# A change to a kernel

A Trainium2 kernel in raw Bass. Each change is traced through the code before it is run; then its result is given, and at the end why.

## The inputs

From the reference program:

~~~python
D_MODEL = 2048
BATCH = 1
SEQ = 256
DEPTH = 2
D_MIX = D_MODEL
D_POOL = D_MIX // 2
POOL_WINDOWS = (2, 4, 8, 16)
N_POOL_GROUPS = len(POOL_WINDOWS)
POOL_C = D_POOL // N_POOL_GROUPS
N_HEADS = 8
NOPE_DIM = 128
ROPE_DIM = 64
V_DIM = 128
D_ATT = N_HEADS * V_DIM
Q_LORA = D_MODEL // 4
KV_LORA = D_MODEL // 4
ROPE_THETA = 10000.0
Q_BLOCK = 128
D_IN = D_POOL + Q_LORA + KV_LORA + ROPE_DIM
D_FF = 5632
CONV_W = 3
PLE_DIM = 256
EPS = 1e-6
kernel_name = 'hybrid_pool_mla_convffn_ple'
_drawn_inputs = setup_inputs
def setup_inputs(seed: int = 0) -> dict:
    key = jax.random.key(seed)
    ks = jax.random.split(key, 24)
    f32 = jnp.float32
    def nrm(k, shape, fan_in):
        return jax.random.normal(k, shape, f32) * (fan_in ** -0.5)
    def gain(k, shape):
        return 1.0 + 0.02 * jax.random.normal(k, shape, f32)
    return {
        'x': jax.random.normal(ks[0], (BATCH, SEQ, D_MODEL), f32),
        'p': jax.random.normal(ks[1], (DEPTH, BATCH, SEQ, PLE_DIM), f32),
        'positions': jnp.broadcast_to(jnp.arange(SEQ, dtype=jnp.int32), (BATCH, SEQ)),
        'norm_mix_g': gain(ks[2], (DEPTH, D_MODEL)),
        'w_in': nrm(ks[3], (DEPTH, D_MODEL, D_IN), D_MODEL),
        'pool_w': nrm(ks[4], (DEPTH, N_POOL_GROUPS, POOL_C, POOL_C), POOL_C),
        'pool_scale': gain(ks[5], (DEPTH, D_POOL)),
        'q_norm_g': gain(ks[6], (DEPTH, Q_LORA)),
        'w_uq': nrm(ks[7], (DEPTH, Q_LORA, N_HEADS * (NOPE_DIM + ROPE_DIM)), Q_LORA),
        'kv_norm_g': gain(ks[8], (DEPTH, KV_LORA)),
        'w_ukv': nrm(ks[9], (DEPTH, KV_LORA, N_HEADS * (NOPE_DIM + V_DIM)), KV_LORA),
        'w_out': nrm(ks[10], (DEPTH, D_MIX, D_MODEL), D_MIX),
        'norm_ffn_g': gain(ks[11], (DEPTH, D_MODEL)),
        'w_up': nrm(ks[12], (DEPTH, D_MODEL, 2 * D_FF), D_MODEL),
        'conv_w': nrm(ks[13], (DEPTH, CONV_W, D_FF), CONV_W),
        'conv_b': 0.01 * jax.random.normal(ks[14], (DEPTH, D_FF), f32),
        'w_down': nrm(ks[15], (DEPTH, D_FF, D_MODEL), D_FF),
        'norm_ple_g': gain(ks[16], (DEPTH, D_MODEL)),
        'w_ple': nrm(ks[17], (DEPTH, PLE_DIM, D_MODEL), PLE_DIM),
        'w_ple_gate': nrm(ks[18], (DEPTH, D_MODEL, D_MODEL), D_MODEL),
        'final_norm_g': gain(ks[19], (D_MODEL,)),
    }
def setup_inputs(seed=0):
    import zlib
    import numpy as np
    out = dict(_drawn_inputs(seed))
    spreads = {}
    factors = {'norm_mix_g': 3.844,
     'pool_scale': 3.944,
     'q_norm_g': 8.0,
     'kv_norm_g': 8.0,
     'norm_ffn_g': 3.499,
     'conv_b': 8.0,
     'norm_ple_g': 8.0,
     'final_norm_g': 2.917}
    for name, (base, spread) in spreads.items():
        noise = np.random.default_rng([zlib.crc32(name.encode()), seed]).standard_normal(out[name].shape)
        drawn = base * np.exp(spread * noise) if base else spread * noise
        out[name] = __import__('jax').numpy.asarray(drawn.astype(out[name].dtype))
    for name, factor in factors.items():
        out[name] = (out[name] * factor).astype(out[name].dtype)
    return out
~~~

## The kernel

This version passes the check below. Parts that the changes do not touch are left out, as marked.

~~~python
from contextlib import ExitStack
import numpy as np
import concourse.bass as bass
from concourse import mybir
P = 128
F32 = mybir.dt.float32
F32R = mybir.dt.float32r
I32 = mybir.dt.int32
ACT = mybir.ActivationFunctionType
ALU = mybir.AluOpType
POOL_WINDOWS = (2, 4, 8, 16)
HEADS, NOPE, ROPE, VDIM = 8, 128, 64, 128
THETA = 10000.0
EPS = 1e-6
# ... lines 15 to 21 stand in the diff
DVE_REDUCED = 18
BLK = 512
T_BANKS = 4
def layer_plan(d_model, d_ff):
    n_blk = d_model // BLK
    units = d_ff // BLK
    kt = d_model // P
    per_block = kt // 4
    c, chunk = 0, {}
    for name, n in (("cq", per_block), ("ckv", per_block), ("kr", 1), ("pool", 2 * per_block), ("uq", 3),
                    ("ukv", 4), ("poolw", 2), ("out", n_blk * per_block), ("ffn", units * 3 * per_block),
# ... lines 33 to 36 left out
    for name, n in (("cq", 1), ("ckv", 1), ("kr", 1), ("pool", 2), ("qrope", 1), ("qnope", 2), ("knope", 2),
                    ("v", 2), ("poolw", 2), ("out", n_blk), ("ffn", units * (2 + n_blk)), ("ple", 2 * n_blk)):
# ... lines 39 to 54 left out
    for i in range(2):
        last[block["poolw"] + i] = 2 * (chunk["poolw"] + i)
# ... lines 57 to 76 left out
def build(nc, x, p, positions, norm_mix_g, w_in, pool_w, pool_scale, q_norm_g, w_uq, kv_norm_g, w_ukv,
          w_out, norm_ffn_g, w_up, conv_w, conv_b, w_down, norm_ple_g, w_ple, w_ple_gate, final_norm_g, out):
    L, D, _ = w_in.shape
    S = x.shape[1]
# ... lines 81 to 84 left out
    TT = S // P
    plan = layer_plan(D, D_FF)
    N_BLK, UNITS, KT = plan["n_blk"], plan["units"], plan["kt"]
    CH, BL, JB = plan["chunk"], plan["block"], plan["job"]
    CHUNKS, BLOCKS, JOBS = plan["chunks"], plan["blocks"], plan["jobs"]
    LKT = LORA // P
# ... lines 91 to 93 left out
    assert CHUNKS % RAW_SLOTS == 0 and 2 * CHUNKS % HALF_SLOTS == 0 and 12 % RAW_SLOTS == 0
# ... lines 95 to 97 left out
    G_MIX, G_FFN, G_PLE = 0, KT, 2 * KT
    POOL_S = 3 * KT
# ... lines 100 to 103 left out
    G_KV = G_Q + LKT
    N_PRM = G_KV + LKT
    ROWS_G = 3 * KT + PKT
    with ExitStack() as ctx:
        def sb(name, shape, dt=F32, scope=ctx):
            return scope.enter_context(nc.sbuf_tensor(name, shape, dt))
        def sem(name):
            return ctx.enter_context(nc.semaphore(name))
        raw = sb("raw", [P, RAW_SLOTS, CHUNK])
        w_hi = sb("w_hi", [P, HALF_SLOTS, HALF], F32R)
        w_lo = sb("w_lo", [P, HALF_SLOTS, HALF], F32R)
        xa = (sb("xa_hi", [P, KT, S], F32R), sb("xa_lo", [P, KT, S], F32R))
        xb = (sb("xb_hi", [P, KT, S], F32R), sb("xb_lo", [P, KT, S], F32R))
        h = sb("h", [P, TT, D])
        ident = sb("ident", [P, P])
        mask = sb("mask", [P, 2 * P])
        band_hi = sb("band_hi", [P, len(POOL_WINDOWS), 3 * P], F32R)
        band_lo = sb("band_lo", [P, len(POOL_WINDOWS), 16], F32R)
# ... lines 122 to 128 stand in the diff
        rstd = {n: sb(f"rstd_{n}", [P, TT]) for n in ("mix", "q", "kv", "ffn", "ple", "final")}
        part = sb("part", [P, TT, 2])
        mean = sb("mean", [P, TT])
        consts = sb("consts", [P, 5, TT])
        C_D, C_LORA, C_EPS, C_POWER, C_HALF = range(5)
        mx = sb("mx", [P, 2, TT])
        nmx = sb("nmx", [P, 2, TT])
        psums = sb("psums", [P, 2, TT])
        prec = sb("prec", [P, 2, TT])
        with ExitStack() as scope:
            rows_g = sb("rows_g", [ROWS_G, L, P], scope=scope)
            rows_c = [sb(f"rows_c{i}", [2 * FKT, L, P], scope=scope) for i in range(2)]
# ... lines 141 to 145 left out
            ang = sb("ang", [P, TT, ROPE // 2], scope=scope)
            turns = sb("turns", [P, 2, TT, ROPE // 2], scope=scope)
            red = sb("red", [P, 2, TT, ROPE // 2], scope=scope)
            table_word = sb("table_word", [P, 1], scope=scope)
            sq_x = sb("sq_x", [P, TT, N_BLK - 1, BLK], scope=scope)
        with ExitStack() as scope:
            with ExitStack() as early:
                lat = sb("lat", [P, 2, TT, BLK], scope=early)
                kr_tok = sb("kr_tok", [P, TT, P], scope=early)
# ... lines 155 to 169 stand in the diff
            gate_tok = sb("gate_tok", [P, TT, BLK], scope=scope)
            up_tok = sb("up_tok", [P, TT, BLK], scope=scope)
            conv = sb("conv", [P, 4, S], scope=scope)
            sig = sb("sig", [P, 4, S], scope=scope)
# ... lines 174 to 180 stand in the diff
        with ExitStack() as scope:
            fin_g = sb("fin_g", [P, D], scope=scope)
        acc = [ctx.enter_context(nc.psum_tensor(f"acc{i}", [P, 2, BLK], F32)) for i in range(2)]
        tps = ctx.enter_context(nc.psum_tensor("tps", [P, T_BANKS, BLK], F32))
        raw_landed = [sem(f"raw_landed{i}") for i in range(RAW_SLOTS)]
        slot_seen = sem("slot_seen")
        scores_seen = sem("scores_seen")
        hi_done = sem("hi_done")
        lo_done = sem("lo_done")
        w_used = sem("w_used")
# ... lines 191 to 206 left out
        prm_ready = sem("prm_ready")
# ... lines 208 to 219 left out
        upool_hi = sem("upool_hi")
# ... lines 221 to 238 left out
        g_hi = sem("g_hi")
        g_lo = sem("g_lo")
# ... lines 241 to 246 left out
        HJ = KT // 2
        def half_of(m):
            return m % HALF_SLOTS
        def block_ready(eng, l, b, v=None):
            base = l * (2 * CHUNKS) if v is None else l * (2 * CHUNKS) + v * 24
            eng.wait_ge(w_used, base + (HALF_SLOTS + LAST[b] + 1))
        def scalar_of(col):
            return prm[:, col:col + 1]
        block = ctx.enter_context(nc.Block())
        @block.sync
        def _(sp):
            def load(l, c, pieces):
                slot = c % RAW_SLOTS
                sp.wait_ge(lo_done, 2 * CHUNKS * l + 2 * c + 2)
                sp.sem_inc(slot_seen, 1)
                src, width, shape = pieces
                dst = raw[:, slot, 0:width]
                if shape is not None:
                    dst = dst.rearrange("p (a b) -> p a b", b=shape)
                sp.dma_start(dst, src).then_inc(raw_landed[slot], 16)
            def rows(w, l, k0, nk, cols, n):
                view = w.rearrange("l (k p) n -> l p k n", p=P)
                return view[bass.ds(l, 1), :, bass.ds(k0, nk), bass.ds(cols, n)].rearrange("l p k n -> p (l k) n")
            def square(w, l, k4, col):
                return rows(w, l, 4 * k4, 4, col, BLK), CHUNK, BLK
            def heads_cols(w, l, width, k0, nk, c0, n):
                view = w.rearrange("l (p k) (h c) -> l p (k h) c", k=LKT, c=width)
                return view[bass.ds(l, 1), :, HEADS * k0:HEADS * (k0 + nk), c0:c0 + n].rearrange(
                    "l p k n -> p (l k) n")
            for i, g in enumerate((norm_mix_g, norm_ffn_g, norm_ple_g)):
                sp.dma_start(rows_g[KT * i:KT * (i + 1)], g.rearrange("l (k p) -> k l p", p=P)).then_inc(
# ... lines 278 to 280 left out
            with sp.Fori(0, L) as l:
                c = CH["cq"]
                for col in (D_POOL, D_POOL + LORA):
                    for k in range(KT // 4):
                        load(l, c, square(w_in, l, k, col))
                        c += 1
                load(l, c, (rows(w_in, l, 0, KT, D_POOL + 2 * LORA, ROPE), KT * ROPE, ROPE))
                c += 1
                for col in (0, BLK):
                    for k in range(KT // 4):
# ... lines 291 to 300 left out
                for i in range(2):
                    src = pool_w[bass.ds(l, 1), 2 * i:2 * i + 2].rearrange("l g (k p) n -> p (l g k) n", p=P)
# ... lines 303 to 308 left out
                def gate_up(l, u, c):
                    for col in (0, D_FF):
                        for k in range(KT // 4):
# ... lines 312 to 314 left out
                def load_at(l, c, u12, pieces):
                    slot = c % RAW_SLOTS
                    sp.wait_ge(lo_done, 2 * CHUNKS * l + 2 * u12 + 2 * c + 2)
                    sp.sem_inc(slot_seen, 1)
# ... lines 319 to 322 left out
                with sp.Fori(1, UNITS) as u:
                    u12 = (u - 1) * 12
                    n = c
                    for col in (0, D_FF):
                        for k in range(KT // 4):
# ... lines 328 to 332 left out
                c += 12 * (UNITS - 1)
                for j in range(N_BLK):
                    load(l, c, (rows(w_down, l, 4 * (UNITS - 1), 4, j * BLK, BLK), CHUNK, BLK))
                    c += 1
                for i in range(2):
                    load(l, c, (rows(w_ple, l, 0, 2, i * 2 * BLK, 2 * BLK), CHUNK, 2 * BLK))
                    c += 1
                    for j in (2 * i, 2 * i + 1):
                        for k in range(KT // 4):
                            load(l, c, square(w_ple_gate, l, k, j * BLK))
                            c += 1
                assert c == CHUNKS
            for c in range(AHEAD // 2):
                sp.wait_ge(lo_done, 2 * CHUNKS * L + 2 * c + 2)
                sp.sem_inc(raw_landed[c % RAW_SLOTS], 16)
# ... lines 348 to 353 left out
        def _(pool):
            n = [0]
            def step(ins):
                n[0] += 1
                ins.then_inc(pool_setup, 1)
            def after():
                pool.wait_ge(pool_setup, n[0])
            step(pool.memset(ident[:, :], 0.0))
            step(pool.memset(mask[:, :], 0.0))
            for i, value in enumerate((1.0 / D, 1.0 / LORA, EPS, -0.5, 0.5)):
                step(pool.memset(consts[:, i, :], value))
            step(pool.iota(inv_cnt[:, :], [[1, 16]], base=1, channel_multiplier=0,
                           allow_small_or_imprecise_dtypes=True))
            after()
            step(pool.affine_select(out=ident[:, :], in_=ident[:, :], compare_op=ALU.not_equal, fill=1.0,
                                    base=0, pattern=[[-1, P]], channel_multiplier=1))
            step(pool.affine_select(out=mask[:, P:2 * P], in_=mask[:, P:2 * P], compare_op=ALU.is_ge,
                                    fill=MASKED, base=0, pattern=[[-1, P]], channel_multiplier=1))
# ... lines 372 to 376 left out
            for i in range(ROPE // 2):
                f = np.float32(1.0) / np.power(np.float32(THETA), np.float32(2 * i) / np.float32(ROPE))
                step(pool.memset(inv_freq[:, i:i + 1], float(f)))
# ... lines 380 to 390 left out
            for g, w in enumerate(POOL_WINDOWS):
                step(pool.memset(band[:, g, :], 1.0 / w))
            after()
            pool.wait_ge(dve_setup, 1)
            for g, w in enumerate(POOL_WINDOWS):
                step(pool.tensor_copy(band[:, g, 0:w], inv_cnt[:, 0:w]))
            after()
            for g, w in enumerate(POOL_WINDOWS):
                for c0, cn in ((0, 2 * P), (2 * P, P)):
                    b = band[:, g, c0:c0 + cn]
                    step(pool.affine_select(out=b, in_=b, compare_op=ALU.is_ge, fill=0.0, base=0,
                                            pattern=[[1, cn]], channel_multiplier=-1))
                    after()
                    step(pool.affine_select(out=b, in_=b, compare_op=ALU.is_ge, fill=0.0, base=w - 1,
                                            pattern=[[-1, cn]], channel_multiplier=1))
            after()
            for g in range(len(POOL_WINDOWS)):
                for c0 in (0, 2 * P):
                    step(pool.tensor_tensor(band[:, g, c0:c0 + P], band[:, g, c0:c0 + P], ident[:, :],
                                            ALU.subtract))
            after()
            step(pool.tensor_copy(band_hi[:, :, :], band[:, :, :]))
            after()
            step(pool.tensor_tensor(band_lo[:, :, :], band[:, :, 0:16], band_hi[:, :, 0:16].bitcast(F32),
                                    ALU.subtract))
            assert n[0] == POOL_SETUP
            pool.wait_ge(x_sq, steps)
            def factor(done, src, dst, n_terms, step0, halved=False):
# ... lines 419 to 430 left out
                ins = pool.tensor_tensor(dst[:, :], mean[:, :], consts[:, C_POWER, :], ALU.pow)
                if halved:
                    ins.then_inc(rstd_step, 1)
                    pool.wait_ge(rstd_step, step0 + k + 3)
                    ins = pool.tensor_tensor(dst[:, :], dst[:, :], consts[:, C_HALF, :], ALU.mult)
# ... lines 436 to 438 left out
            pool.sem_inc(rstd_done, 1)
            with pool.Fori(0, L) as l:
                pool.wait_ge(sq_done, TT * (3 * N_BLK * l + 2))
                factor(5 * l + 0, sumsq[:, :, :], rstd["mix"], C_D, STEPS * l)
                pool.wait_ge(sq_lat_done, 2 * TT * l + TT)
                factor(5 * l + 1, sumsq_lat[:, 0, :], rstd["q"], C_LORA, STEPS * l + 4)
                pool.wait_ge(sq_lat_done, 2 * TT * l + 2 * TT)
                factor(5 * l + 2, sumsq_lat[:, 1, :], rstd["kv"], C_LORA, STEPS * l + 6)
                pool.wait_ge(sq_done, TT * (3 * N_BLK * l + N_BLK + 2))
                factor(5 * l + 3, sumsq[:, :, :], rstd["ffn"], C_D, STEPS * l + 8)
# ... lines 449 to 454 stand in the diff
            pool.dma_start(fin_g[:, :], final_norm_g.rearrange("(o n) -> o n", o=1).broadcast_to([P, D])).then_inc(
                fin_landed, 16)
            pool.wait_ge(sq_done, TT * (3 * N_BLK * L + 2))
            factor(5 * L, sumsq[:, :, :], rstd["final"], C_D, STEPS * L)
        @block.scalar
        def _(act):
            copy = nc.scalar.activation
            x_v = x.rearrange("o (t p) n -> p (o t) n", p=P)
            def load_x(j):
# ... lines 464 to 469 left out
            for c0, g in ((G_Q, q_norm_g), (G_KV, kv_norm_g)):
                act.dma_start(prm_all[:, 0:L, c0:c0 + LKT], g.rearrange("l (p k) -> p l k", k=LKT)).then_inc(
# ... lines 472 to 474 left out
            def split(l, m):
                c = m // 2
                act.wait_ge(raw_landed[c % RAW_SLOTS], l * (CHUNKS // RAW_SLOTS * 16) + (c // RAW_SLOTS * 16 + 16))
                act.wait_ge(w_used, l * (2 * CHUNKS) + m + 1)
                copy(w_hi[:, half_of(m), :], raw[:, c % RAW_SLOTS, (m % 2) * HALF:(m % 2 + 1) * HALF],
# ... lines 480 to 483 left out
            act.sem_inc(sq_done, TT)
# ... lines 485 to 496 left out
            def squares(l, j, number):
                act.wait_ge(h_ready, 3 * N_BLK * l + N_BLK + number)
                for t in range(TT):
                    act.wait_ge(sq_done, TT * (3 * N_BLK * l + number) + t + 1)
                    copy(sq_h[:, t, :], h[:, t, j * BLK:(j + 1) * BLK], ACT.Square,
# ... lines 502 to 504 left out
            with act.Fori(0, L) as l:
                act.wait_ge(prm_ready, l + 1)
                mix_job = lambda i: gained(l, JB["mix"] + i, xa, 2 * i, G_MIX + 2 * i, hT_hi)
# ... lines 508 to 553 left out
                def pooled(i):
                    b = BL["pool"] + i
                    block_ready(act, l, b)
                    for t in range(TT):
                        copy(up_[0][:, t, :], acc[b % 2][:, t, :], ACT.Copy,
                             scale=rstd["mix"][:, t:t + 1]).then_inc(upool_hi, 1)
# ... lines 560 to 572 left out
                def qk(b, kt, number=None):
                    if number is None:
# ... lines 575 to 577 left out
                    for k in range(2):
                        whole(l, b, k, xa[0][:, kt + 2 * k:kt + 2 * k + 2, :].rearrange("p a b -> p (a b)"), qk_hi)
# ... lines 580 to 602 left out
                def pool_rows(n):
                    b = BL["poolw"] + n
# ... lines 605 to 635 left out
                def out_job(j):
                    for i in (2 * j, 2 * j + 1):
                        norm_job(JB["ffn_norm"], i, xa, G_FFN)
# ... lines 639 to 650 left out
                def split_u(l, v, m):
                    c = m // 2
                    act.wait_ge(raw_landed[c % RAW_SLOTS],
                                l * (CHUNKS // RAW_SLOTS * 16) + v * (12 // RAW_SLOTS * 16)
                                + (c // RAW_SLOTS * 16 + 16))
                    act.wait_ge(w_used, l * (2 * CHUNKS) + v * 24 + (m + 1))
                    copy(w_hi[:, half_of(m), :], raw[:, c % RAW_SLOTS, (m % 2) * HALF:(m % 2 + 1) * HALF],
                         ACT.Copy).then_inc(hi_done, 1)
                def unit(l, u, v, with_down):
                    m0 = 2 * CH["ffn"] + (16 if with_down else 0)
# ... lines 661 to 671 left out
                    if with_down:
                        go(0, 2)
                        at_block(-1)
                        act.wait_ge(g_done, UNITS * l + u)
                        copy(gt[0][:, :, :], conv[:, :, :], ACT.Copy).then_inc(g_hi, 1)
# ... lines 677 to 681 left out
                    act.wait_ge(conv_done, UNITS * l + u + 1)
                    copy(sig[:, :, :], conv[:, :, :], ACT.Tanh, scale=0.5).then_inc(tanh_done, 1)
# ... lines 684 to 688 left out
                with act.Fori(1, UNITS) as u:
                    unit(l, u, u - 1, True)
                act.wait_ge(g_done, UNITS * l + UNITS)
                copy(xa[0][:, 0:4, :], conv[:, :, :], ACT.Copy).then_inc(g_hi, 1)
                d0 = 2 * (CHUNKS - plan["n_blk"] * 4 - 2 - N_BLK)
# ... lines 694 to 742 left out
                steps(l, e0 + 32, e0 + 34)
                gate_tanh(3)
            squares(L, N_BLK - 1, 0)
        @block.vector
        def _(dve):
            n = [0]
            def step(ins):
                n[0] += 1
                ins.then_inc(dve_setup, 1)
# ... lines 752 to 758 stand in the diff
            step(dve.reciprocal(inv_cnt[:, :], inv_cnt[:, :]))
            for i in range(2):
                step(dve.memset(krt[i][ROPE:P, 0, :].bitcast(F32), 0.0))
                step(dve.memset(krt[i][0:ROPE, 1, :].bitcast(F32), 0.0))
            dve.wait_ge(pos_landed, 16)
            step(dve.tensor_copy(pos_f[:, :], pos_i[:, :]))
            after()
            dve.wait_ge(pool_setup, 10 + ROPE // 2)
            for t in range(TT):
                step(dve.tensor_scalar(ang[:, t, :], inv_freq[:, :], pos_f[:, t:t + 1], None, ALU.mult))
            after()
            for i in range(2):
                step(dve.tensor_scalar(turns[:, i], ang[:, :, :], float(1.0 / (2.0 * np.pi)), 0.25 * i, ALU.mult,
# ... lines 772 to 774 left out
            step(dve.tensor_scalar(turns[:, :], turns[:, :], magic, None, ALU.add))
            after()
            step(dve.tensor_scalar(turns[:, :], turns[:, :], magic, None, ALU.subtract))
            after()
            parts = [6.28125]
            parts.append(float(np.float32(np.float64(2 * np.pi - parts[0]) // 2.0 ** -20 * 2.0 ** -20)))
            parts.append(float(np.float32(2 * np.pi - parts[0] - parts[1])))
            for i in range(2):
                step(dve.scalar_tensor_tensor(red[:, i], turns[:, i], -parts[0], ang[:, :, :], ALU.mult, ALU.add))
            after()
            for c in parts[1:]:
                step(dve.scalar_tensor_tensor(red[:, :], turns[:, :], -c, red[:, :], ALU.mult, ALU.add))
                after()
            step(dve.tensor_scalar(red[:, 1], red[:, 1], float(np.pi / 2), None, ALU.add))
# ... lines 789 to 802 stand in the diff
                    base = l * (2 * CHUNKS)
                else:
                    base = l * (2 * CHUNKS) + v * 24
                dve.wait_ge(hi_done, base + (m + 1))
                dve.wait_ge(w_used, base + (m + 1))
                dve.tensor_tensor(w_lo[:, half_of(m), :], raw[:, c % RAW_SLOTS, (m % 2) * HALF:(m % 2 + 1) * HALF],
                                  w_hi[:, half_of(m), :].bitcast(F32), ALU.subtract).then_inc(lo_done, 1)
            def steps(l, a, b):
                for m in range(a, b):
                    split(l, m + AHEAD)
            split(0, 0)
            split(0, 1)
            def lo(dst, src, hi, gain=None):
                if gain is None:
                    return dve.tensor_tensor(dst, src, hi.bitcast(F32), ALU.subtract)
                return dve.scalar_tensor_tensor(dst, src, gain, hi.bitcast(F32), ALU.mult, ALU.subtract)
            def gained(l, job, dst, kt, gain, hi_sem, value):
                dve.wait_ge(hi_sem, value)
                for i in range(2):
                    ins = lo(dst[1][:, kt + i, :], tps[:, job % T_BANKS, i * S:(i + 1) * S], dst[0][:, kt + i, :],
                             scalar_of(gain + i))
                ins.then_inc(t_done, 1)
            with dve.Fori(0, L) as l:
                dve.wait_ge(prm_ready, l + 1)
                mix_job = lambda i: gained(l, JB["mix"] + i, xa, 2 * i, G_MIX + 2 * i, hT_hi, 3 * HJ * l + i + 1)
# ... lines 828 to 857 left out
                dve.tensor_tensor(o1, o1, kr_tmp[:, 0], ALU.subtract)
# ... lines 859 to 864 left out
                lo(krt[1][0:ROPE, 0, :], bank[0:ROPE], krt[0][0:ROPE, 0, :])
                lo(krt[1][ROPE:P, 1, :], bank[ROPE:P], krt[0][ROPE:P, 1, :]).then_inc(t_done, 1)
# ... lines 867 to 869 left out
                def pooled(i):
                    b = BL["pool"] + i
                    for t in range(TT):
                        dve.wait_ge(upool_hi, 2 * TT * l + TT * i + t + 1)
                        lo(up_[1][:, t, :], acc[b % 2][:, t, :], up_[0][:, t, :],
                           rstd["mix"][:, t:t + 1]).then_inc(acc_free[b % 2], 1)
                def diffs(i):
                    for k in range(2):
# ... lines 878 to 881 left out
                        lo(two(xb[1]), tps[:, job % T_BANKS, :], two(xb[0])).then_inc(t_done, 1)
# ... lines 883 to 890 left out
                for t in range(TT):
                    q = acc[b % 2][:, t, :].rearrange("p (h c) -> p h c", c=ROPE)
                    o = qr_tok[:, t, :].rearrange("p (h c) -> p h c", c=ROPE)
                    tmp = [qr_tmp[:, i, :].rearrange("p (h c) -> p h c", c=half) for i in range(2)]
# ... lines 895 to 902 left out
                    dve.tensor_tensor(o1, o1, tmp[0], ALU.subtract).then_inc(qr_step, 1)
# ... lines 904 to 907 left out
                def qk(b, kt, number):
                    for k in range(2):
                        dve.wait_ge(qk_hi, 8 * l + number + k + 1)
                        two = lambda x: x[:, kt + 2 * k:kt + 2 * k + 2, :].rearrange("p a b -> p (a b)")
                        lo(two(xa[1]), acc[b % 2][:, k, :], two(xa[0])).then_inc(acc_free[b % 2], 1)
# ... lines 913 to 920 left out
                for i in range(2):
# ... lines 922 to 924 left out
                    lo(two(qrt[1]), tps[:, job % T_BANKS, :], two(qrt[0])).then_inc(t_done, 1)
                steps(l, 44, 46)
                for i in range(2):
                    b = BL["v"] + i
                    for t in range(TT):
                        dve.wait_ge(v_hi, 4 * l + 2 * i + t + 1)
                        lo(v[1][:, t, i * BLK:(i + 1) * BLK], acc[b % 2][:, t, :],
                           v[0][:, t, i * BLK:(i + 1) * BLK]).then_inc(acc_free[b % 2], 1)
                steps(l, 46, 48)
                def pool_rows(n):
                    b = BL["poolw"] + n
                    for i in range(4):
# ... lines 937 to 939 left out
                        ins = lo(xb[1][:, kt, :], acc[b % 2][:, i // 2, (i % 2) * S:(i % 2 + 1) * S],
# ... lines 941 to 943 left out
                for i in range(HEADS + 2):
                    k = i % 2
                    if i < HEADS:
                        bank = tps[:, JS[i] % T_BANKS]
                        dve.wait_ge(t_ready, JOBS * l + JS[i] + 1)
                        dve.sem_inc(scores_seen, 1)
# ... lines 950 to 959 left out
                    if i >= 2:
                        dve.wait_ge(y_hi, HEADS * l + i - 1)
                        lo(xb[1][:, PKT + i - 2, :], tps[:, JY[i - 2] % T_BANKS, 0:S],
                           xb[0][:, PKT + i - 2, :]).then_inc(t_done, 1)
                    if 1 <= i <= HEADS:
                        dve.wait_ge(pt_hi, HEADS * l + i)
                        lo(pt[1][:, :], tps[:, JT[i - 1] % T_BANKS, 0:3 * P], pt[0][:, :]).then_inc(t_done, 1)
# ... lines 967 to 980 left out
                def add_block(l, b, j, v, finished):
# ... lines 982 to 985 left out
                    if finished:
                        dve.wait_ge(acc_free[b % 2], BLOCKS * l + 2 * (b // 2 + 2))
                        dve.sem_inc(h_ready, 1)
                def out_job(j):
                    for i in (2 * j, 2 * j + 1):
                        gained(l, JB["ffn_norm"] + i, xa, 2 * i, G_FFN + 2 * i, hT_hi, 3 * HJ * l + HJ + i + 1)
# ... lines 992 to 1007 left out
                def unit(l, u, vv, with_down):
                    m0 = 2 * CH["ffn"] + (16 if with_down else 0)
                    b0 = BL["ffn"] + (2 if with_down else 0)
                    j0 = JB["ffn"] + (4 if with_down else 0)
                    c0 = 8 * UNITS * l + 8 * u
# ... lines 1013 to 1017 left out
                    def tap(t, ft):
                        return prm[:, bass.ds(4 * u + (TAP[t] + ft), 1)]
                    def gate_t(ft):
                        return tps[:, (j0 + ft // 2) % T_BANKS, (ft % 2) * S:(ft % 2 + 1) * S]
                    if with_down:
                        go(0, 2)
                        dve.wait_ge(g_hi, UNITS * l + u)
                        lo(gt[1][:, :, :], conv[:, :, :], gt[0][:, :, :]).then_inc(g_lo, 1)
                    go(2, 11)
                    for ft in range(4):
                        if ft % 2 == 0:
                            job_ready(ft // 2)
                        dve.tensor_scalar(conv[:, ft, :], gate_t(ft), tap(2, ft),
                                          prm[:, bass.ds(4 * u + (BIAS + ft), 1)], ALU.mult,
                                          ALU.add).then_inc(conv_step, 1)
                    for ft in range(4):
                        dve.wait_ge(conv_step, c0 + (ft + 1))
                        dve.scalar_tensor_tensor(conv[:, ft, 1:S], gate_t(ft)[:, 0:S - 1], tap(1, ft), conv[:, ft, 1:S],
                                                 ALU.mult, ALU.add).then_inc(conv_step, 1)
                    for ft in range(4):
                        dve.wait_ge(conv_step, c0 + (4 + ft + 1))
                        ins = dve.scalar_tensor_tensor(conv[:, ft, 2:S], gate_t(ft)[:, 0:S - 2], tap(0, ft),
                                                       conv[:, ft, 2:S], ALU.mult, ALU.add)
# ... lines 1041 to 1043 left out
                    dve.sem_inc(conv_done, 1)
                    go(11, 14)
                    dve.wait_ge(tanh_done, UNITS * l + u + 1)
                    dve.scalar_tensor_tensor(conv[:, :, :], sig[:, :, :], 1.0, conv[:, :, :], ALU.add,
                                             ALU.mult).then_inc(silu_done, 1)
                    go(14, 16)
                    def gated():
                        dve.wait_ge(silu_done, UNITS * l + u + 1)
                        for k in range(2):
                            job_ready(2 + k)
                            two = conv[:, 2 * k:2 * k + 2, :].rearrange("p a b -> p (a b)")
# ... lines 1055 to 1057 left out
                        dve.sem_inc(g_done, 1)
                    if with_down:
                        go(16, 19)
                        add_block(l, b0 + 2, 0, vv, False)
                        gated()
                        go(19, 21)
                        add_block(l, b0 + 3, 1, vv, False)
                        go(21, 23)
                        add_block(l, b0 + 4, 2, vv, False)
                        go(23, 24)
                        add_block(l, b0 + 5, 3, vv, False)
                    else:
                        gated()
# ... lines 1071 to 1078 stand in the diff
                def ple_job(j):
                    for i in (2 * j, 2 * j + 1):
                        gained(l, JB["ple_norm"] + i, xb, 2 * i, G_PLE + 2 * i, hT_hi, 3 * HJ * l + 2 * HJ + i + 1)
                steps(l, d0, d0 + 1)
                dve.wait_ge(p_hi, l + 1)
                two = lambda x: x[:, :, :].rearrange("p a b -> p (a b)")
                lo(two(ppt[1]), tps[:, JB["p"] % T_BANKS, :], two(ppt[0])).then_inc(t_done, 1)
                steps(l, d0 + 1, d0 + 2)
                for j in range(N_BLK):
                    add_block(l, bd + j, j, None, True)
# ... lines 1089 to 1091 left out
                def gate(j):
# ... lines 1093 to 1101 left out
                                                 ALU.mult).then_inc(ple_step, 1)
                    for t in range(TT):
                        hb = h[:, t, j * BLK:(j + 1) * BLK]
                        dve.wait_ge(ple_step, TT * N_BLK * l + TT * j + t + 1)
                        ins = dve.scalar_tensor_tensor(hb, sg[:, j % 2, t, :], 0.5, hb, ALU.mult, ALU.add)
                    ins.then_inc(h_ready, 1)
                steps(l, e0 + 2, e0 + 12)
                gate(0)
                steps(l, e0 + 12, e0 + 20)
                gate(1)
# ... lines 1112 to 1118 stand in the diff
            dve.wait_ge(rstd_done, 5 * L + 2)
            dve.wait_ge(h_ready, 3 * N_BLK * L + N_BLK)
            for j in range(N_BLK):
                for t in range(TT):
                    hb = h[:, t, j * BLK:(j + 1) * BLK]
                    dve.scalar_tensor_tensor(hb, hb, rstd["final"][:, t:t + 1], fin_g[:, j * BLK:(j + 1) * BLK],
                                             ALU.mult, ALU.mult).then_inc(fin_done, 1)
        @block.tensor
        def _(pe):
            pe.sem_inc(w_used, HALF_SLOTS)
            pe.wait_ge(rows_landed, 16 * 4)
            pe.wait_ge(pool_setup, 9)
            for l in range(L):
                pe.transpose(tps[:, l, 0:ROWS_G], rows_g[:, l, :], ident[0:ROWS_G, 0:ROWS_G])
            pe.wait_ge(conv_landed, 16 * 3)
            for l in range(L):
                pe.transpose(tps[:, l, TAP[0]:TAP[2]], rows_c[0][:, l, :], ident[0:2 * FKT, 0:2 * FKT])
                pe.transpose(tps[:, l, TAP[2]:G_Q], rows_c[1][:, l, :], ident[0:2 * FKT, 0:2 * FKT]).then_inc(prm_t, 1)
            def three(dst, a_hi, a_lo, b_hi, b_lo, first, last):
                pe.matmul(dst, a_hi, b_hi, start=first, stop=False)
# ... lines 1139 to 1146 stand in the diff
                if v is None:
                    pe.wait_ge(acc_free[b % 2], BLOCKS * l + 2 * (b // 2 + 1))
                else:
                    pe.wait_ge(acc_free[b % 2], BLOCKS * l + (2 + N_BLK) * v + 2 * (b // 2 + 1))
            def square_half(l, m, b, x, kt, first, last, v=None):
                hi, lo = halves(l, m, v)
                if first:
                    free_acc(l, b, v)
                for k in range(2):
                    cols = slice(k * BLK, (k + 1) * BLK)
                    for t in range(TT):
                        tok = slice(t * P, (t + 1) * P)
                        ins = three(acc[b % 2][:, t, :], x[0][:, kt + k, tok], x[1][:, kt + k, tok], hi[:, cols],
                                    lo[:, cols], first and k == 0, last and k == 1)
                ins.then_inc(w_used, 1)
            def square_halves(l, m, b, x, a, z, v=None):
                for i in range(a, z):
                    square_half(l, m + i, b, x, 2 * i, i == 0, i == KT // 2 - 1, v)
            def new_job(l, job, v=None):
                pe.wait_ge(t_done, JOBS * l + (job + 1) if v is None else JOBS * l + 4 * v + (job + 1))
# ... lines 1167 to 1169 left out
            def block_split(l, b, v=None):
                if v is None:
# ... lines 1172 to 1182 left out
            with pe.Fori(0, L) as l:
# ... lines 1184 to 1189 left out
                for i in range(4):
                    jobs_split(l, JB["mix"] + 2 * i + 1)
                    square_halves(l, m, b, xa, 2 * i, 2 * i + 2)
# ... lines 1193 to 1198 left out
                square_halves(l, m, b, xa, 0, 4)
                def turn_lat(i, job):
                    pe.wait_ge(lat_norm, 2 * l + i + 1)
                    for k in range(2):
                        turn(l, job + k, lambda t, n: lat[:, i, t, :].rearrange("p (f k) -> p f k", k=LKT)[
                            :, :, 2 * k + n])
                turn_lat(0, JB["cq"])
                square_halves(l, m, b, xa, 4, 8)
                m, b = 2 * CH["kr"], BL["kr"]
                hi, lo = halves(l, m)
                free_acc(l, b)
                for t in range(TT):
                    tok = slice(t * P, (t + 1) * P)
                    for k in range(KT):
                        cols = slice(k * ROPE, (k + 1) * ROPE)
                        ins = three(acc[b % 2][:, t, 0:ROPE], xa[0][:, k, tok], xa[1][:, k, tok], hi[:, cols],
                                    lo[:, cols], k == 0, k == KT - 1)
                ins.then_inc(w_used, 2)
                m, b = 2 * CH["pool"], BL["pool"]
                square_halves(l, m, b, xa, 0, 2)
                pe.wait_ge(kr_step, 3 * l + 3)
                bank = new_job(l, JB["kr"])
                for t in range(TT):
                    ins = pe.transpose(bank[:, t * P:(t + 1) * P], kr_tok[:, t, :], ident[:, :])
                ins.then_inc(t_ready, 1)
                turn_lat(1, JB["ckv"])
                square_halves(l, m, b, xa, 2, 8)
                def diffs(i):
# ... lines 1227 to 1229 left out
                    for k in range(2):
# ... lines 1231 to 1233 left out
                        for n in range(2):
                            f = slice((2 * k + n) * P, (2 * k + n + 1) * P)
                            d = bank[:, n * S:(n + 1) * S]
                            pe.matmul(d, up_[0][:, 0, f], band_hi[:, g, 0:S], start=True, stop=False)
                            pe.matmul(d, up_[1][:, 0, f], band_hi[:, g, 0:S], start=False, stop=False)
                            pe.matmul(d[:, 0:16], up_[0][:, 0, f], band_lo[:, g, :], start=False, stop=False)
                            pe.matmul(d[:, P:S], up_[0][:, 1, f], band_hi[:, g, S:S + P], start=False, stop=False)
                            ins = pe.matmul(d[:, P:S], up_[1][:, 1, f], band_hi[:, g, S:S + P], start=False,
# ... lines 1242 to 1244 left out
                square_halves(l, m, b, xa, 0, 2)
                diffs(0)
                square_halves(l, m, b, xa, 2, 8)
                m, b = 2 * CH["uq"], BL["qrope"]
                jobs_split(l, JB["cq"] + 1)
                free_acc(l, b)
                for i in range(2):
                    hi, lo = halves(l, m + i)
                    for k in range(2):
                        cols = slice(k * BLK, (k + 1) * BLK)
                        for t in range(TT):
                            tok = slice(t * P, (t + 1) * P)
                            kt = 2 * i + k
                            ins = three(acc[b % 2][:, t, :], xb[0][:, LAT_Q + kt, tok], xb[1][:, LAT_Q + kt, tok],
                                        hi[:, cols], lo[:, cols], kt == 0, kt == LKT - 1)
                    ins.then_inc(w_used, 1)
                def by_feature(m, b, lat_t):
                    parts = []
                    for n in range(2):
                        free_acc(l, b + n)
                        for i in range(2):
                            for k in range(LKT):
                                if n == 0 and i == 0:
                                    parts.append(halves(l, m + k))
                                hi, lo = parts[k]
                                for bank in range(2):
# ... lines 1271 to 1273 left out
                                    ins = three(dst, hi[:, cols], lo[:, cols], xb[0][:, lat_t + k, :],
# ... lines 1275 to 1286 left out
                for i in range(2):
                    turn(l, JB["qrope"] + i, lambda t, n: qr_tok[:, t, (2 * i + n) * P:(2 * i + n + 1) * P])
                m, b = m + LKT, BL["v"]
                parts = []
                for n in range(2):
                    free_acc(l, b + n)
                    for k in range(LKT):
                        if n == 0:
                            parts.append(halves(l, m + k))
                        hi, lo = parts[k]
                        cols = slice(n * BLK, (n + 1) * BLK)
                        for t in range(TT):
                            tok = slice(t * P, (t + 1) * P)
                            ins = three(acc[(b + n) % 2][:, t, :], xb[0][:, LAT_KV + k, tok],
                                        xb[1][:, LAT_KV + k, tok], hi[:, cols], lo[:, cols], k == 0, k == LKT - 1)
# ... lines 1302 to 1305 left out
                def scores(i):
                    bank = new_job(l, JS[i]) if i > 0 else tps[:, JS[0] % T_BANKS]
                    for t in range(TT):
# ... lines 1309 to 1311 left out
                        three(dst, xa[0][:, Q_T + i, tok], xa[1][:, Q_T + i, tok], xa[0][:, K_T + i, 0:nk],
                              xa[1][:, K_T + i, 0:nk], True, False)
# ... lines 1314 to 1326 left out
                    bank = new_job(l, JT[i])
                    for n in range(3):
                        ins = pe.transpose(bank[:, n * P:(n + 1) * P], prob[:, i % 2, n * P:(n + 1) * P],
                                           ident[:, :])
                    ins.then_inc(t_ready, 1)
                def pool_out(i):
                    b = BL["poolw"] + i
                    hi, lo = halves(l, 2 * (CH["poolw"] + i))
                    free_acc(l, b)
                    for g in range(2):
                        for n in range(2):
                            dst = acc[b % 2][:, g, n * S:(n + 1) * S]
                            for k in range(2):
                                cols = slice((2 * g + k) * S + n * P, (2 * g + k) * S + (n + 1) * P)
                                d = DIFF + 4 * i + 2 * g + k
                                ins = three(dst, hi[:, cols], lo[:, cols], xb[0][:, d, :], xb[1][:, d, :], k == 0,
                                            k == 1)
                    ins.then_inc(w_used, 2)
                jobs_split(l, JB["qrope"] + 1)
                block_split(l, BL["v"])
                m_out, b_out = 2 * CH["out"], BL["out"]
                for i in range(HEADS + 2):
                    if i < HEADS:
                        scores(i)
                    if 2 <= i <= HEADS:
                        outputs(i - 2)
# ... lines 1353 to 1357 left out
                    elif i <= HEADS:
                        j, k = (i - 1) // 4, (i - 1) % 4
                        if j == 0 and k == 2:
                            block_split(l, BL["poolw"] + 1)
# ... lines 1362 to 1386 left out
                def down(m, b, g, v=None):
                    for i in range(2):
                        hi, lo = halves(l, m + i, v)
                        if i == 0:
                            free_acc(l, b, v)
                        for k in range(2):
                            cols = slice(k * BLK, (k + 1) * BLK)
                            for t in range(TT):
                                tok = slice(t * P, (t + 1) * P)
                                ft = 2 * i + k
                                ins = three(acc[b % 2][:, t, :], g[0][:, ft, tok], g[1][:, ft, tok], hi[:, cols],
                                            lo[:, cols], ft == 0, ft == 3)
                        ins.then_inc(w_used, 1)
                        yield i
                def unit(u, v, with_down):
                    m0 = 2 * CH["ffn"] + (16 if with_down else 0)
# ... lines 1403 to 1408 left out
                    if with_down:
                        square_halves(l, m0, b0, xa, 0, 8, v)
                    else:
                        square_halves(l, m0, b0, xa, 0, 2, v)
# ... lines 1413 to 1415 left out
                        square_halves(l, m0, b0, xa, 2, 6, v)
                        jobs_split(l, JB["ffn_norm"] + 7)
                        square_halves(l, m0, b0, xa, 6, 8, v)
                    square_halves(l, m0 + 8, b0 + 1, xa, 0, 3, v)
                    turn_rows(gate_tok, b0, 0)
                    square_halves(l, m0 + 8, b0 + 1, xa, 3, 8, v)
                    if with_down:
                        pe.wait_ge(g_lo, UNITS * l + u)
# ... lines 1424 to 1431 left out
                with pe.Fori(1, UNITS) as u:
                    unit(u, u - 1, True)
                m, b = 2 * (CH["ple"] - N_BLK), BL["ple"] - N_BLK
                pe.wait_ge(g_lo, UNITS * l + UNITS)
                for j in range(N_BLK):
                    for i in down(m + 2 * j, b + j, xa):
# ... lines 1438 to 1444 left out
                m, b = 2 * CH["ple"], BL["ple"]
                jobs_split(l, JB["p"])
                for i in range(2):
                    parts = [halves(l, m), None]
                    for n in range(2):
                        free_acc(l, b + n)
                        cols = slice(n * BLK, (n + 1) * BLK)
                        for k in range(2):
                            if n == 0 and k == 1:
                                parts[1] = halves(l, m + 1)
                            hi, lo = parts[k]
                            for t in range(TT):
                                tok = slice(t * P, (t + 1) * P)
                                ins = three(acc[(b + n) % 2][:, t, :], ppt[0][:, k, tok], ppt[1][:, k, tok],
                                            hi[:, cols], lo[:, cols], k == 0, k == 1)
# ... lines 1460 to 1491 left out
~~~

## The check

Each version is built for the chip and then run in the instruction-level simulator with its race detector on. The run must end, and the outputs must be finite and agree with the reference within bounds. A version can fail by a data race, a semaphore race, a deadlock, NaN or inf, wrong values, a read of memory that it has not written, or a refusal by the build. The simulator fills memory that was never written with NaN and refuses most reads of bytes that still belong to an earlier tile.

## Change 1, to the kernel above

~~~diff
--- before.py
+++ after.py
@@ -15,7 +15,7 @@
 MASKED = -3.0e38
 CHUNK = 2048
 HALF = CHUNK // 2
-RAW_SLOTS = 3
+RAW_SLOTS = 4
 HALF_SLOTS = 6
 AHEAD = 4
 POOL_SETUP = 44 + 4 * len(POOL_WINDOWS) + 4 * len(POOL_WINDOWS)
@@ -122,7 +122,7 @@
         cos = sb("cos", [P, TT, ROPE // 2])
         sin = sb("sin", [P, TT, ROPE // 2])
         prm_all = sb("prm_all", [P, L + 1, N_PRM])
-        prm = sb("prm", [P, N_PRM])
+        prm = prm_all[:, L, :]
         krt = (sb("krt_hi", [P, 2, S], F32R), sb("krt_lo", [P, 2, S], F32R))
         sumsq = sb("sumsq", [P, TT, N_BLK])
         sumsq_lat = sb("sumsq_lat", [P, 2, TT])
@@ -155,15 +155,16 @@
                 kr_in = sb("kr_in", [P, TT, ROPE], scope=early)
                 kr_tmp = sb("kr_tmp", [P, 2, TT, ROPE // 2], scope=early)
                 sq_lat = sb("sq_lat", [P, TT, BLK], scope=early)
+            with ExitStack() as early:
+                qr_tok = sb("qr_tok", [P, TT, BLK], scope=early)
+                qr_tmp = sb("qr_tmp", [P, 2, BLK // 2], scope=early)
             v = (sb("v_hi", [P, TT, HEADS * VDIM], F32R, scope=scope),
                  sb("v_lo", [P, TT, HEADS * VDIM], F32R, scope=scope))
             qrt = (sb("qrt_hi", [P, HEADS // 2, S], F32R, scope=scope),
                    sb("qrt_lo", [P, HEADS // 2, S], F32R, scope=scope))
-            up_ = (sb("upool_hi", [P, TT, BLK], F32R, scope=scope),
-                   sb("upool_lo", [P, TT, BLK], F32R, scope=scope))
             with ExitStack() as early:
-                qr_tok = sb("qr_tok", [P, TT, BLK], scope=early)
-                qr_tmp = sb("qr_tmp", [P, 2, BLK // 2], scope=early)
+                up_ = (sb("upool_hi", [P, TT, BLK], F32R, scope=early),
+                       sb("upool_lo", [P, TT, BLK], F32R, scope=early))
             prob = sb("prob", [P, 2, 3 * P], scope=scope)
             pt = (sb("pt_hi", [P, 3 * P], F32R, scope=scope), sb("pt_lo", [P, 3 * P], F32R, scope=scope))
         with ExitStack() as scope:
@@ -174,7 +175,7 @@
             gt = (sb("gt_hi", [P, 4, S], F32R, scope=scope), sb("gt_lo", [P, 4, S], F32R, scope=scope))
             p_tok = sb("p_tok", [P, TT, PLE], scope=scope)
             ppt = (sb("ppt_hi", [P, 2, S], F32R, scope=scope), sb("ppt_lo", [P, 2, S], F32R, scope=scope))
-            sq_h = sb("sq_h", [P, TT, BLK], scope=scope)
+            sq_h = sb("sq_h", [P, TT, BLK], mybir.dt.bfloat16, scope=scope)
         with ExitStack() as scope:
             pw = sb("pw", [P, 2, TT, 2 * BLK], scope=scope)
             sg = sb("sg", [P, 2, TT, BLK], scope=scope)
@@ -449,6 +450,9 @@
                 pool.wait_ge(t_ready, JOBS * l + JB["ffn"] + 1)
                 pool.dma_start(p_tok[:, :, :], p_v[bass.ds(l, 1)].rearrange("l p t n -> p (l t) n")).then_inc(
                     p_landed, 16)
+                pool.wait_ge(g_hi, UNITS * l + UNITS)
+                pool.tensor_tensor(xa[1][:, 0:4, :], conv[:, :, :], xa[0][:, 0:4, :].bitcast(F32),
+                                   ALU.subtract).then_inc(g_lo, 1)
                 pool.wait_ge(sq_done, TT * (3 * N_BLK * l + 2 * N_BLK + 2))
                 factor(5 * l + 4, sumsq[:, :, :], rstd["ple"], C_D, STEPS * l + 12, halved=True)
             pool.wait_ge(h_ready, 3 * N_BLK * L + N_BLK)
@@ -752,7 +756,7 @@
             def after():
                 dve.wait_ge(dve_setup, n[0])
             dve.sem_inc(h_ready, N_BLK)
-            dve.sem_inc(lo_done, HALF_SLOTS)
+            dve.sem_inc(lo_done, 2 * RAW_SLOTS)
             for i in range(2):
                 dve.sem_inc(acc_free[i], 2)
             dve.wait_ge(pool_setup, 8)
@@ -789,14 +793,13 @@
             after()
             step(dve.tensor_scalar(red[:, :], red[:, :], 3.1415925, -3.1415925, ALU.min, ALU.max))
             assert n[0] == DVE_REDUCED
-            step(dve.memset(prm_all[:, L, :], 0.0))
             for l in range(L):
                 dve.wait_ge(prm_t, l + 1)
                 step(dve.tensor_copy(prm_all[:, l, 0:G_Q], tps[:, l, 0:G_Q]))
             after()
             dve.sem_inc(t_done, T_BANKS)
             dve.wait_ge(lat_landed, 16 * 2)
-            dve.tensor_copy(prm[:, :], prm_all[:, 0, :]).then_inc(prm_ready, 1)
+            dve.tensor_copy(prm, prm_all[:, 0, :]).then_inc(prm_ready, 1)
             def split(l, m, v=None):
                 c = m // 2
                 if v is None:
@@ -1071,8 +1074,6 @@
                 unit(l, 0, 0, False)
                 with dve.Fori(1, UNITS) as u:
                     unit(l, u, u - 1, True)
-                dve.wait_ge(g_hi, UNITS * l + UNITS)
-                lo(xa[1][:, 0:4, :], conv[:, :, :], xa[0][:, 0:4, :]).then_inc(g_lo, 1)
                 d0 = 2 * (CHUNKS - 4 * N_BLK - 2 - N_BLK)
                 e0 = d0 + 2 * N_BLK
                 bd = BL["ple"] - N_BLK
@@ -1112,7 +1113,7 @@
                 steps(l, e0 + 20, e0 + 30)
                 gate(2)
                 steps(l, e0 + 30, e0 + 34)
-                dve.tensor_copy(prm[:, :], prm_all[:, bass.ds(l + 1, 1), :].rearrange("p a b -> p (a b)")).then_inc(
+                dve.tensor_copy(prm, prm_all[:, bass.ds(l + 1, 1), :].rearrange("p a b -> p (a b)")).then_inc(
                     prm_ready, 1)
                 gate(3)
             dve.wait_ge(fin_landed, 16)
@@ -1139,8 +1140,8 @@
                 pe.matmul(dst, a_lo, b_hi, start=False, stop=False)
                 return pe.matmul(dst, a_hi, b_lo, start=False, stop=last)
             def halves(l, m, v=None):
-                base = l * (2 * CHUNKS) + (HALF_SLOTS + m + 1) if v is None else \
-                    l * (2 * CHUNKS) + v * 24 + (HALF_SLOTS + m + 1)
+                base = l * (2 * CHUNKS) + (2 * RAW_SLOTS + m + 1) if v is None else \
+                    l * (2 * CHUNKS) + v * 24 + (2 * RAW_SLOTS + m + 1)
                 pe.wait_ge(lo_done, base)
                 return w_hi[:, half_of(m), :], w_lo[:, half_of(m), :]
             def free_acc(l, b, v=None):
~~~

### Trace

1. Inventory of the hunks.
   - `RAW_SLOTS` 3 to 4: `raw`, `raw_landed`, every `c % RAW_SLOTS`.
   - `prm` becomes the view `prm_all[:, L, :]`.
   - `qr_tok`/`qr_tmp` move to the region start; `up_` moves to an inner scope shared with `prob`/`pt`.
   - `sq_h` becomes bf16.
   - Pool gains a wait on `g_hi` and the `xa[1][:, 0:4, :]` subtract, incrementing `g_lo`.
   - The `lo_done` preset becomes `2 * RAW_SLOTS`.
   - The memset of `prm_all[:, L, :]` goes, and `prm` copies take the view.
   - DVE loses its `g_hi` wait and `g_lo` instruction.
   - `halves` uses `2 * RAW_SLOTS`.

2. Ring counts. Chunks are 4+4+1+8+3+4+2+16 = 42, ffn 11·12 = 132, ple 2+16 = 18, total 192. 192 % 4, 384 % 6 and 12 % 4 are all 0, so the assert holds.

3. Does the ring of four protect `raw`? `load` waits `lo_done >= 384*l + 2*c + 2` with preset 8. At c=3 the wait is 8, met at once; c=4 needs 10, so both halves of chunk 0 are subtracted. At c=191 it needs 384, meaning 376 halves, through chunk 187, slot 3. In the unit loop, `2*u12` adds 24 per trip and the slot repeats since 12 % 4 = 0. ACT's `raw_landed` target for c=5 is 32 on slot 1, its second load. Layer 1 adds 192/4·16 = 768, matching 48 loads per slot.

4. Do PE and the tail agree? `halves` for m=0 waits 8+0+1 = 9, one real `lo_done`. `w_used` keeps preset 6, and `w_hi`/`w_lo` still have six slots, so `block_ready` with `HALF_SLOTS` remains correct. At the tail SP waits 384·L+2 for c=0: that is chunk 188 of the last layer, slot 0, already landed, so the 16 added follows every DMA on that semaphore. The lookahead splits past the last layer touch slot 0 only.

5. Space in bytes. `raw` 32768, weights 49152, `xa`+`xb` 65536, `h` 16384, `ident` 512, `mask` 1024, bands 6400: 171776. `cos`+`sin` 512. `N_PRM` appears to be 48+8+176+8 = 240, giving `prm_all` 2880; `krt` 4096: 179264. Fifteen small tensors padded to 32 bytes (`consts` 64) add 512: 179776. Attention scope: `v` 16384, `qrt` 8192, `up_` 8192 = 32768. Ffn scope: 16384+8192+2048+4096+2048 = 32768. Peak is 212544. The Trainium skill gives about 208 KiB usable of the 224 KiB, 212992. It fits by a few hundred bytes. The old layout was 211456.

6. Offsets in the region. `lat` 0–8192, `qr_tok` 0–4096, `qr_tmp` 4096–6144, `v_hi` 0–8192. `up_hi` 24576–28672, `up_lo` to 32768. `prob` 24576–27648, `pt` to 30720. `p_tok` 24576–26624, `ppt` to 30720, `sq_h` 30720–32768.

7. Can `qr_tok` overwrite a live `lat`? The last reader is PE's `turn_lat(1, JB["ckv"])`, issued before pool halves 2..8 and the qrope block. DVE's rope reads `acc[b % 2]` of qrope, which exists only after that block's `w_used` increments. The Trainium skill's TensorE page says matmuls start and complete in program order, and a transpose is a matmul, so the reads are over. DVE's wait is in lines left out, but that data dependence is unchanged. Norm and squares of `lat` precede `lat_norm`.

8. Can `v_hi` overwrite a live `qr_tok`? PE issues `turn(l, JB["qrope"] + i, ...)` before the v matmuls. ACT's `v[0]` write follows the v block, hence follows both turns. `qr_tmp` is consumed in producing `qr_tok`, which PE has to wait for. No overlap in time.

9. Can `prob` overwrite a live `up_`? `prob` is written after scores(0) of the same layer. `diffs(0)` reads `up_` earlier on PE. The call of `diffs(1)` is in lines left out; `pool_out(1)` needs its results, and the printed head loop shows no diffs call. Nothing printed places it after `scores(0)`; this stays the least visible ordering.

10. `p_tok` now lands on `prob`. Its DMA waits `t_ready >= JOBS*l + JB["ffn"] + 1`, a job PE performs after all head transposes and outputs. `ppt` follows `p_tok`. `sq_h` begins where `pt_lo` ends, and its overlap with `up_lo` existed before. Next layer's `up_` has its old offset.

11. `sq_h` in bf16: the output of `ACT.Square` to SBUF. The ScalarE tables page adds fp32 results into the accumulator, so `sumsq` stays fp32. Lines 502 to 504 are left out; no printed line reads `sq_h`.

12. `prm` view. It is first written in full by `tensor_copy(prm, prm_all[:, 0, :])`, whose source is filled by the `0:G_Q` copies and the latent-gain DMAs over rows `0:L`. So no DMA touches row L. End of layer 0 copies row 1 into row 2; end of layer 1 copies row 2 onto itself. Do two ports corrupt that? Each element is written exactly where it was read, and the hazard described is for shifted overlap. The bytes are initialised, so the removed memset is not missed. `prm[:, bass.ds(...)]` slices a two-dimensional view within 240 columns. Step 18 is asserted before the removed step; Pool waits for 1, and later `after()` uses the recount.

13. Pool's subtract: operands `[P, 4, 256]`, all SBUF, fp32 input and F32R output as with `band_lo`. Is `conv` final? ACT waits `g_done >= 11*l + 11` before the `g_hi` Pool waits on, so both `conv` and `xa[0]` are complete. Has PE stopped reading old `xa[1]`? The last `g_done` needs `job_ready(3)`, the up transpose, after the last gate and up matmuls.

14. `g_lo` now has two incrementers: DVE ten per layer, Pool the eleventh. Could Pool's satisfy PE's wait for 10 at u=10? PE takes that wait right after the up matmuls; the up transposes, whose lines are left out, need up evacuated and feed `gated()`, then ACT, then Pool. The turn's place after the wait is consistent with the printed order, and DVE's tenth precedes its own `gated()`. Could DVE's next-layer increment replace Pool's at 11? DVE cannot reach that layer's units until PE passes the down blocks, which wait for 11.

15. The removed DVE wait. What overwrites `conv` (8192–12288) next? `pw` does, after ple matmuls, which PE issues after `pe.wait_ge(g_lo, UNITS * l + UNITS)`; the next `conv` write is later still. DVE's following splits and `lo` of `ppt` have their own waits. On Pool, the `p_tok` DMA precedes the new wait, and the ple `sq_done` needs finished down blocks anyway, so no cycle forms.

16. Weighing. No printed line yields a fault. The riskiest access is the new `prob` over `up_hi`, leaning on the unprinted place of `diffs(1)`; next is the margin of a few hundred bytes. For the Pool subtract, `pool.wait_ge(g_hi, UNITS * l + UNITS)` closes it. The forecast is that this version passes.

Verdict before the run: it passes the check (chance of passing: 82 in 100).

### Result

The version failed with a data race.

~~~text
RaceCondition: Single-core race (core 0)
WRITE(w_hi) without proper synchronization with prior op READ(w_hi) which is DVE instruction #61, but this WRITE is only synchronized with DVE instructions through #60.
Prior Instruction I-2805 : DVE TensorTensor wait:S[w_used]>=R[DVE_tmp_2801] out=[dt.float32r@w_lo_set+5120:[[6144, 128], [1, 1024]]] in=[dt.float32@raw_set+1024:[[8192, 128], [1, 1024]], dt.float32@w_hi_set+5120:[[6144, 128], [1, 1024]]] op=AluOpType.subtract  update:S[lo_done]++1
Current Instruction I-1327 : ACT Activation wait:S[w_used]>=R[Activation_tmp_1324] out=[dt.float32r@w_hi_set+5120:[[6144, 128], [1, 1024]]] in=[dt.float32@raw_set+7168:[[8192, 128], [1, 1024]], 0, 1, 0] func=ActivationFunctionType.Copy  update:S[hi_done]++1
~~~

## Trying a fix

ACT's copy into `w_hi` slot 5 (`w_hi_set+5120`) from `raw_set+7168` (ring slot 3) is half 23. DVE #61 reads `w_hi` slot 5 and `raw_set+1024`, ring slot 0: half 17, the unused second half of chunk 8, `kr`. PE waits only for half 16, then `ins.then_inc(w_used, 2)` releases half 17 too, so `w_used` never covers that subtract. With `RAW_SLOTS = 3`, loading chunk 11 waited for chunk 8's subtracts, and `raw_landed` carried this to ACT. `RAW_SLOTS = 4` makes it wait only for chunk 7's. PE must wait for the odd half's `lo_done` before releasing it. `pool_out` has the same slip with halves 49 and 51. Mending PE's two releases keeps the deeper ring.

~~~diff
--- before.py
+++ after.py
@@ -1208,4 +1208,5 @@
                 m, b = 2 * CH["kr"], BL["kr"]
                 hi, lo = halves(l, m)
+                halves(l, m + 1)
                 free_acc(l, b)
                 for t in range(TT):
@@ -1334,4 +1335,5 @@
                     b = BL["poolw"] + i
                     hi, lo = halves(l, 2 * (CH["poolw"] + i))
+                    halves(l, 2 * (CH["poolw"] + i) + 1)
                     free_acc(l, b)
                     for g in range(2):
~~~

Each double `w_used` release now follows both subtracts, so ACT's wait covers DVE's read. No count or space changes. A deadlock would need DVE to await PE's block before the odd split; the lookahead of four, and `steps(l, 46, 48)` before the heads, make that unlikely. The remaining risk is a second fault that the early stop hid, such as the reuse of `up_` by `prob`, whose ordering rests partly on left-out lines. Chance of passing: 75 in 100.

The patched version passed the check.

The run confirms an order that clears the check; the patched version was not run on a chip. The patch cures the fault. Its waits stand before the whole block, earlier than the release needs. The `pool_out` hunk was not tested alone: no message names its halves, and left-out lines may order them already. "`w_used` never covers" is too strong: half 18's release covers it. "PE must wait" is too: a `lo_done` wait in ACT's `split` could serve.

## Why change 1 failed

The rule is the message's: a write needs synchronisation with the prior read. A count proves only the work whose completion it marks and what was ordered before its increments. Before the change the load's threshold of 24, less the preset of 6, proved 18 finished halves and hid the early credit; less 8, it proves 16. By the code a corrupted `w_lo` half here would be dead and is rewritten in order, so only the checker objects; the patch makes the order real but changes no value that the printed code uses.

The trace in hindsight. Step 4 missed the fault. Its sentence "`w_hi`/`w_lo` still have six slots, so `block_ready` with `HALF_SLOTS` remains correct" is true of `block_ready`, but the step never asked who proves that DVE's read of `w_hi` is over before ACT reuses the slot. The printed `ins.then_inc(w_used, 2)`, after a single `halves` call, was the place to ask.

Step 3 computed the ring's new distance correctly, but tested it only for `raw`. Applying it to `w_hi` at c=11 shows m=17 uncovered. Step 16's "No printed line yields a fault" is false, and so is its forecast: the printed double release after one `halves` call yields the fault. The trace named no second definite fault. The `prob` over `up_hi` overlay it ranked riskiest is also in the patched version, which passed.

To carry over. When a ring is deepened, recompute what its waits prove for the other rings whose reuse leans on them. For each increment that frees slots, and above all one larger than one, check that it is ordered after the last use of every slot it frees, or that another wait orders the reusing write after that use.
